# Two stacked transformer blocks: attention, convolution, Fourier, gated feed-forward, modulated norms

A Trainium2 kernel in Tile, and a series of changes to it. Each change is traced through the code, then its result is given.

The kernel keeps activations feature-major in SBUF as [128, 2, 256] slots and streams the weights of its matmuls through `Weights`, which loads chunks from DRAM ahead of use and splits each into a rounded part and a remainder on ScalarE and VectorE. `mm3` multiplies these pairs with three matmuls per weight tile into PSUM banks. `block1` runs layers that end in a layer norm, and `block2` runs a latent and a context stream with RMS norms whose scale, shift and gate come from `self.mods`. The columns of `self.mods` are computed on VectorE by jobs that `ada_plan` queues and `ada_ready` flushes, while attention and convolution run as generators beside the matmuls. The framework derives semaphores and slot reuse from the tiles each instruction reads and writes, so the order of the code fixes the order of every dependent pair.

## The inputs

The reference program's inputs, by name, type and shape:

~~~text
x: float32 [1, 256, 1024]
w_in: float32 [2, 1024, 6912]
attn_sinks: float32 [2, 8]
conv_w: float32 [2, 3, 512]
w_branch_a: float32 [2, 512, 1024]
w_branch_b: float32 [2, 512, 1024]
w_branch_c: float32 [2, 512, 1024]
w_out: float32 [2, 1024, 1024]
ln1_g: float32 [2, 1024]
ln1_b: float32 [2, 1024]
w_ffn_gate: float32 [2, 1024, 2816]
w_ffn_up: float32 [2, 1024, 2816]
w_ffn_down: float32 [2, 2816, 1024]
ln2_g: float32 [2, 1024]
ln2_b: float32 [2, 1024]
c_2: float32 [1, 1024]
ctx_2: float32 [1, 256, 1024]
c_ctx_2: float32 [1024]
w_ada_2: float32 [2, 1024, 9216]
b_ada_2: float32 [2, 9216]
g_ffn1_2: float32 [2, 1024]
w1_ffn1_2: float32 [2, 1024, 2816]
w3_ffn1_2: float32 [2, 1024, 2816]
w2_ffn1_2: float32 [2, 2816, 1024]
g_mix_2: float32 [2, 1024]
w_in_2: float32 [2, 1024, 1952]
w_dw_2: float32 [2, 31, 384]
b_dw_2: float32 [2, 384]
ln_g_conv_2: float32 [2, 384]
ln_b_conv_2: float32 [2, 384]
w_pw_conv_2: float32 [2, 384, 1024]
b_pw_conv_2: float32 [2, 1024]
g_qnorm_2: float32 [2, 384]
w_uq_2: float32 [2, 384, 768]
g_kvnorm_2: float32 [2, 256]
w_ukv_2: float32 [2, 256, 1024]
w_o_mla_2: float32 [2, 512, 1024]
w_fourier_2: float32 [2, 512, 1024]
b_fourier_2: float32 [2, 1024]
w_bgate_2: float32 [2, 1024, 3072]
b_bgate_2: float32 [2, 3072]
w_out_2: float32 [2, 1024, 1024]
g_ffn2_2: float32 [2, 1024]
w1_ffn2_2: float32 [2, 1024, 2816]
w3_ffn2_2: float32 [2, 1024, 2816]
w2_ffn2_2: float32 [2, 2816, 1024]
g_final_2: float32 [1024]
~~~

## The kernel

This version passes the check below. Parts that the changes do not touch are left out, as marked.

~~~python
import numpy as np
import concourse.bass as bass
import concourse.tile as tile
from concourse import mybir
from concourse.masks import make_identity
F32 = mybir.dt.float32
F32R = mybir.dt.float32r
BF16 = mybir.dt.bfloat16
I32 = mybir.dt.int32
AF = mybir.ActivationFunctionType
ALU = mybir.AluOpType
AX = mybir.AxisListType
PSUM = bass.MemoryType.PSUM
P = 128
D = 1024
KD = D // P
T = 256
DEPTH = 2
NHID = 22
ALPHA = (2 * DEPTH) ** 0.25
NADA = 72
BIG = 1.0e30
GROUPS = [(0, 4), (4, 10), (10, 16), (16, 22)]
PERM_HEADS = [0, 4, 1, 5, 2, 6, 3, 7]
A_Q, A_K, A_V, B_H, B_B, B_C, C_Q, C_K, C_V, G_A, G_B, G_C = 0, 4, 5, 6, 10, 14, 18, 22, 26, 30, 38, 46
W1_G1 = [A_K, A_V, A_Q, A_Q + 1, A_Q + 2, A_Q + 3, C_Q, C_Q + 1]
W1_G2 = [C_K, C_K + 1, C_Q + 2, C_K + 2, C_Q + 3, C_K + 3]
Z_A, Z_G, Z_CQ, Z_CKV, Z_KR, Z_F = 0, 3, 6, 9, 11, 12
W2_G1 = [Z_CKV, Z_CKV + 1, Z_KR, Z_CQ, Z_CQ + 1, Z_CQ + 2, Z_G, Z_A]
W2_G2 = [Z_G + 1, Z_A + 1, Z_G + 2, Z_A + 2, Z_F, Z_F + 1, Z_F + 2, Z_F + 3]
def _tiles(w):
    k, m = w.shape
    return w.reshape(k // P, P, m // P, P).transpose(0, 2, 1, 3)
def _chunks(blocks):
    a = np.concatenate(blocks, axis=0)
    n = a.shape[0]
    return a.reshape(n // 8, 8, P, P).transpose(0, 2, 1, 3).reshape(n // 8, P, 8 * P)
def _km(t, ms, ks=None):
    ks = range(t.shape[0]) if ks is None else ks
    return np.stack([t[k, m] for k in ks for m in ms])
def _mk(t, ms, ks=None):
    ks = range(t.shape[0]) if ks is None else ks
    return np.stack([t[k, m] for m in ms for k in ks])
# ... lines 44 to 46 left out
    def gu(hs):
        return np.stack([t[k, h] for h in hs for t in (tg, tu) for k in range(KD)])
    def down(hs):
        return _mk(td, range(KD), hs)
# ... lines 51 to 61 left out
def _head_cols(w, perm):
    k, m = w.shape
    return w.reshape(k, m // 64, 64)[:, perm].reshape(k, m)
def _rope_perm():
    return np.array([8, 9, 10, 11, 12, 13, 14, 15, 0, 1, 2, 3, 4, 5, 6, 7,
                     24, 25, 26, 27, 28, 29, 30, 31, 16, 17, 18, 19, 20, 21, 22, 23])
# ... lines 68 to 110 left out
def _cols(v):
    return v.reshape(-1, P).T
# ... lines 113 to 117 left out
    def add(name, a):
        nonlocal n
        parts.append(a)
        at[name] = (n, a.shape[1])
        n += a.shape[1]
# ... lines 123 to 157 left out
class Weights:
    def __init__(self, kb, dram, ahead_split, ahead_load):
        self.kb, self.dram, self.n = kb, dram, dram.shape[0]
        self.loaded = self.split = self.pos = 0
        self.raw, self.parts = {}, {}
        self.ahead_split, self.ahead_load = ahead_split, ahead_load
    def load(self, upto):
        kb = self.kb
        while self.loaded < min(upto, self.n):
            c = self.loaded
            m = 1 if c < 2 else min(kb.CPD, self.n - c)
            raw = kb.sb.tile([P, kb.CPD, 1024], F32, tag="raw", bufs=kb.NRAW, name=f"raw{c}")
# ... lines 170 to 173 left out
    def do_split(self, upto):
        kb = self.kb
        while self.split < min(upto, self.n):
            c = self.split
            self.load(c + 1)
            raw = self.raw.pop(c)
            hi = kb.sb.tile([P, 8, P], F32R, tag="wh", bufs=kb.NSPLIT, name=f"wh{c}")
            lo = kb.sb.tile([P, 8, P], F32R, tag="wl", bufs=kb.NSPLIT, name=f"wl{c}")
            f = hi.rearrange("p a b -> p (a b)")
            kb.act(f, raw, AF.Copy)
            self.last_split = kb.nc.vector.tensor_tensor(
                lo.rearrange("p a b -> p (a b)"), raw, f.bitcast(F32), ALU.subtract)
            self.parts[c] = (hi, lo)
            self.split += 1
    def get(self):
        c = self.pos
        self.pos += 1
        self.load(c + 1 + self.ahead_load)
        self.do_split(c + 1 + self.ahead_split)
        return self.parts.pop(c)
class Kernel:
    NRAW, NSPLIT, NS, NADA, CPD = 6, 6, 46, 2, 1
    def __init__(self, tc, sb, ps, aps, vec_at):
        self.tc, self.nc, self.sb, self.ps = tc, tc.nc, sb, ps
        self.aps, self.vec_at = aps, vec_at
        self.n = 0
        self.sides = []
        self.ticks = 0
        self.ada_jobs, self.ada_every, self.ada_next = [], 1.0, 0.0
        self.cur, self.cur_i = None, 8
    def act(self, out, in_, func, bias=0.0, scale=1.0, accum_out=None):
        kw = {}
        if not (isinstance(bias, float) and bias == 0.0):
            kw["bias"] = bias
        if not (isinstance(scale, float) and scale == 1.0):
            kw["scale"] = scale
        if accum_out is not None:
            kw["accum_out"] = accum_out
        self.nc.scalar.activation(out, in_, func, **kw)
    def tt(self, out, a, b, op):
        self.nc.vector.tensor_tensor(out, a, b, op)
    def stt(self, out, a, s, b, op0, op1):
        self.nc.vector.scalar_tensor_tensor(out, a, s, b, op0, op1)
    def ts(self, out, a, s1, s2, op0, op1=None):
        if op1 is None:
            self.nc.vector.tensor_scalar(out, a, s1, None, op0)
        else:
            self.nc.vector.tensor_scalar(out, a, s1, s2, op0, op1)
    def slot(self, name, r=False, shape=(P, 2, T)):
        self.n += 1
        return self.sb.tile(list(shape), F32R if r else F32, tag="s", bufs=self.NS, name=f"{name}_{self.n}")
    def small(self, name, n=2):
        self.n += 1
        return self.sb.tile([P, n], F32, tag="small", bufs=24, name=f"{name}_{self.n}")
    def bank(self, tag, name):
        self.n += 1
        return self.ps.tile([P, 2, T], F32, tag=tag, bufs={"mm": 4, "at": 2}.get(tag, 1), name=f"{name}_{self.n}")
    def vec(self, name, l=0):
        a, n = self.vec_at[(name, l)]
        return self.vecs[:, a:a + n]
# ... lines 234 to 241 left out
    def finish(self, side):
        if side in self.sides:
            self.sides.remove(side)
        for _ in side:
            pass
# ... lines 247 to 254 left out
    def wchunk(self):
        if self.cur is not None:
            self.tick()
        self.cur, self.cur_i = self.w.get(), 8
        return self.cur
    def mm(self, out, a, b, start, stop):
        self.nc.tensor.matmul(out, a, b, start=start, stop=stop)
    def mm3(self, out, a, b, start, stop):
        self.mm(out, a[0], b[0], start, False)
        self.mm(out, a[0], b[1], False, False)
        self.mm(out, a[1], b[0], False, stop)
    def split_pair(self, name, src, scale=1.0):
        hi = self.slot(name + "h", True)
        lo = self.slot(name + "l", True)
        self.split_into(hi, lo, src, scale)
        return hi, lo
    def split_into(self, hi, lo, src, scale=1.0):
        self.act(hi, src, AF.Copy, scale=scale)
        if scale == 1.0:
            self.tt(lo, src, hi.bitcast(F32), ALU.subtract)
        else:
            self.stt(lo, src, scale, hi.bitcast(F32), ALU.mult, ALU.subtract)
    def split_affine(self, hi, lo, src, bias):
        self.act(hi, src, AF.Identity, bias=bias)
        self.stt(lo, src, bias, hi.bitcast(F32), ALU.add, ALU.subtract)
    def linear(self, nm, xs, ks, done, first_outer=0, name="mm"):
        i = 0
        if first_outer:
            banks = [self.bank("mm", name) for _ in range(first_outer // 2)]
            for kk, k in enumerate(ks):
                for m in range(first_outer):
                    w = self.wtile()
                    lastk = kk == len(ks) - 1
                    self.mm3(banks[m // 2][:, m % 2, :], w, xs[k], kk == 0 and m % 2 == 0, lastk and m % 2 == 1)
            for b in range(first_outer // 2):
                done(b, banks[b], 2)
            i = first_outer
        while i < nm:
            n = min(2, nm - i)
            bank = self.bank("mm", name)
            for j in range(n):
                for kk, k in enumerate(ks):
                    w = self.wtile()
                    self.mm3(bank[:, j, :], w, xs[k], kk == 0, kk == len(ks) - 1)
            done(i // 2, bank, n)
            i += n
    def rsqrt(self, v, n=2):
        y, t = self.small("rs", n), self.small("rt", n)
        self.ts(y.bitcast(I32), v.bitcast(I32), -0.5, float(0x5F3759DF), ALU.mult, ALU.add)
        for _ in range(3):
            self.stt(t, y, -0.5, y, ALU.mult, ALU.mult)
            self.tt(t, t, v, ALU.mult)
            self.stt(y, t, 1.5, y, ALU.add, ALU.mult)
        return y
    def colsum(self, parts, tag="st"):
        n = len(parts)
        bank = self.bank(tag, "cs")
        for b in range(2):
            for j, t in enumerate(parts):
                self.nc.tensor.transpose(bank[:, b, j * P:(j + 1) * P], t[:, b * P:(b + 1) * P], self.ident)
        out = self.small("cs")
        self.nc.vector.tensor_reduce(out, bank[:, :, :n * P], AX.X, ALU.add)
        return out
    def spread(self, out, v):
        for b in range(2):
            self.nc.tensor.transpose(out[:, b * P:(b + 1) * P], v[:, b:b + 1].to_broadcast([P, P]), self.ident)
    def setup(self):
        nc, sb = self.nc, self.sb
        a = self.aps
        self.w = Weights(self, a["w"], self.NSPLIT - 2, 4)
        self.xs_raw = [self.slot("x") for _ in range(4)]
        for j in range(4):
            nc.sync.dma_start(self.xs_raw[j], a["x"][:, 2 * j:2 * j + 2, :])
        self.w.load(4)
        nv = a["vecs"].shape[1]
        self.vecs = sb.tile([P, nv], F32, name="vecs")
        self.ident = sb.tile([P, P], F32, name="ident")
        self.ones768 = sb.tile([P, P], F32, name="ones768")
        nc.gpsimd.memset(self.ones768, 1.0 / 768)
        make_identity(nc, self.ident)
        nc.scalar.dma_start(self.vecs, a["vecs"])
        self.dist = sb.tile([P, 2, 384], F32, name="dist")
        nc.scalar.dma_start(self.dist, a["dist"].rearrange("p (a b) -> p a b", a=2))
        self.rope = sb.tile([P, T], F32, name="rope")
        nc.scalar.dma_start(self.rope, a["rope"])
        self.dft_h = sb.tile([P, 1280], F32R, name="dft_h")
        self.dft_l = sb.tile([P, 1280], F32R, name="dft_l")
        self.cb = sb.tile([P, 2, D], F32, name="cb")
        nc.scalar.dma_start(self.cb[:, 0, :], a["c"].partition_broadcast(P))
        nc.scalar.dma_start(self.cb[:, 1, :], a["c_ctx"].partition_broadcast(P))
        self.mods = sb.tile([P, DEPTH, 2, NADA], F32, name="mods")
        self.convpad = sb.tile([P, 3, T + 32], F32, name="convpad")
        nc.gpsimd.memset(self.convpad, 0.0)
        self.cpad = [sb.tile([P, T + 2], F32, name=f"cpad{j}") for j in range(2)]
        for j in range(2):
            nc.gpsimd.memset(self.cpad[j], 0.0)
# ... lines 351 to 358 left out
    def ada_plan(self, l, lo, hi, every):
        self.ada_flush()
        def job(c):
            def run():
                raw = self.sb.tile([P, 1024], F32, tag="ada", bufs=self.NADA, name=f"ada{l}_{c}")
                with self.tc.issue_after(self.w.last_load.ins):
                    self.nc.sync.dma_start(raw, self.aps["w_ada"][l, c])
                for s in range(2):
                    if s == 1 and l == DEPTH - 1 and c >= 40:
                        continue
                    junk = self.sb.tile([P, 1024], BF16, tag="junk", bufs=1, name=f"junk{l}_{c}_{s}")
                    with self.tc.issue_after(self.w.last_split.ins):
                        self.nc.vector.scalar_tensor_tensor(
                            junk, raw, 1.0, self.cb[:, s, :], ALU.mult, ALU.mult,
                            accum_out=self.mods[:, l, s, c:c + 1])
            return run
        self.ada_jobs = [job(c) for c in range(lo, hi)]
        if l == 0 and lo == 0:
            self.ada_jobs.insert(0, lambda: self.act(self.cb, self.cb, AF.Silu))
        self.ada_every = every
        self.ada_next = self.ticks + every
    def ada_flush(self):
        while self.ada_jobs:
            self.ada_jobs.pop(0)()
    def ada_ready(self, l, i):
        self.ada_flush()
        for s in range(2):
            n0, n1 = 3 * i * KD, 3 * (i + 1) * KD
            if l == DEPTH - 1 and s == 1:
                n1 = min(n1, 40)
            if n1 <= n0:
                continue
            m = self.mods[:, l, s, :]
            self.tt(m[:, n0:n1], m[:, n0:n1], self.vec("b_ada_2", l)[:, n0:n1], ALU.add)
            self.mod[(s, "sh", i)] = m[:, n0:n0 + KD]
            am = self.sb.tile([P, KD], F32, tag=f"am{s}{i}", name=f"am{l}_{s}{i}")
            g = self.vec(("g_ffn1_2", "g_mix_2", "g_ffn2_2")[i], l)
            self.stt(am, m[:, n0 + KD:n0 + 2 * KD], 1.0, g, ALU.add, ALU.mult)
            self.amul[(s, i)] = am
            if n1 < n0 + 3 * KD:
                continue
            gt = m[:, n0 + 2 * KD:n1]
            if i != 1:
                hg = self.sb.tile([P, KD], F32, tag=f"hg{s}{i}", name=f"hg{l}_{s}{i}")
                self.ts(hg, gt, 0.5, None, ALU.mult)
                gt = hg
            self.hgt[(s, i)] = gt
    def layer_vectors(self, l):
        hb = self.sb.tile([P, 24], F32, tag="hbg", name=f"hbg{l}")
        self.ts(hb, self.vec("b_bgate_2", l), 0.5, None, ALU.mult)
        self.hbg = hb
        wd = self.sb.tile([P, 93], F32, tag="wdw", name=f"wdw{l}")
        self.ts(wd, self.vec("w_dw_2", l), 0.5, None, ALU.mult)
        self.wdw = wd
        lb = self.sb.tile([P, 3], F32, tag="hlb", name=f"hlb{l}")
        self.ts(lb, self.vec("ln_b_conv_2", l), 0.5, None, ALU.mult)
        self.hlb = lb
    def ffn_act(self, name, bank, tmp, j):
        s = self.slot(name + "s")
        self.act(s[:, 0, :], bank[:, 0, :], AF.Silu)
        self.tt(tmp[:, j, :], s[:, 0, :], bank[:, 1, :], ALU.mult)
    def ffn_single(self, name, xs, outer, add, before_last=lambda: None):
        mid = {}
        def gu(hs, first_outer=0):
            state = {}
            def done(i, bank, n):
                if i % 2 == 0:
                    state["t"] = self.slot(name + "m")
                self.ffn_act(name, bank, state["t"], i % 2)
                if i % 2 == 1:
                    hi, lo = self.split_pair(name + "mid", state["t"])
                    for j in range(2):
                        mid[hs[i - 1 + j]] = (hi[:, j, :], lo[:, j, :])
            self.linear(2 * len(hs), xs, range(KD), done, first_outer, name)
        def down(hs, last):
            def done(i, bank, n):
                for j in range(n):
                    add(2 * i + j, bank[:, j, :], last)
            self.linear(KD, mid, hs, done, 0, name + "d")
        g = [list(range(a, b)) for a, b in GROUPS]
        if outer == 4:
            gu(g[0], 8)
        else:
            gu(g[0][:2], 4)
            gu(g[0][2:], 4)
        gu(g[1])
        down(g[0], False)
        gu(g[2])
        down(g[1], False)
        gu(g[3])
        before_last()
        down(g[2], False)
        down(g[3], True)
    def ffn_both(self, name, us, add, ctx_done=lambda: None):
        mid = {}
        def act(hs, i, bg, bu):
            s = self.slot(name + "s")
            t = self.slot(name + "m")
            self.act(s, bg, AF.Silu)
            self.tt(t, s, bu, ALU.mult)
            mid[hs[i]] = self.split_pair(name + "mid", t)
        def prod(out, w, x, start, stop):
            f = out.rearrange("p a b -> p (a b)")
            self.mm3(f, w, tuple(p.rearrange("p a b -> p (a b)") for p in x), start, stop)
# ... lines 463 to 489 left out
        def gu(hs):
            for i in range(len(hs)):
# ... lines 492 to 495 left out
                act(hs, i, *b)
        def down(hs, last):
            apart = 5 if last else KD
            for m in range(apart):
# ... lines 500 to 527 left out
    def layer_norm_begin(self):
        self.ln = {"r": [self.slot("r") for _ in range(4)]}
    def layer_norm_add(self, m, psum, scale_x):
        ln = self.ln
        d = ln["r"][m // 2][:, m % 2, :]
        if m == 6:
            ln["r67"] = self.slot("r67")
            ln["q67"] = self.slot("q67")
        r = d if m < 6 else ln["r67"][:, m - 6, :]
        self.tt(r, scale_x, psum, ALU.add)
        g = self.nc.gpsimd
        if m == 1:
            ln["s1"] = self.slot("s1")
            g.tensor_tensor(ln["s1"][:, 0, :], ln["r"][0][:, 0, :], r, ALU.add)
        elif m < 6 and m > 1:
            g.tensor_tensor(ln["s1"][:, 0, :], ln["s1"][:, 0, :], r, ALU.add)
        if m == 5:
            sb = self.bank("at", "lns")
            self.mm(sb[:, 0, :], self.ones768, ln["s1"][:, 0, :], True, True)
            ln["s"] = self.slot("lnsb")
            self.act(ln["s"][:, 0, :], sb[:, 0, :], AF.Copy)
            for j in range(3):
                t = ln["r"][j]
                self.tt(t, t, ln["s"][:, 0:1, :].to_broadcast([P, 2, T]), ALU.subtract)
                q = self.slot("lnq")
                self.act(q, t, AF.Square)
                if j:
                    self.tt(ln["q"], ln["q"], q, ALU.add)
                else:
                    ln["q"] = q
            self.stt(ln["q"][:, 0, :], ln["q"][:, 0, :], 1e-5 * D / P, ln["q"][:, 1, :], ALU.add, ALU.add)
        if m >= 6:
            self.tt(d, r, ln["s"][:, 0, :], ALU.subtract)
            q = ln["q67"][:, m - 6, :]
            self.act(q, d, AF.Square)
            if m == 6:
                self.tt(q, q, ln["q"][:, 0, :], ALU.add)
    def layer_norm_end(self, gname, bname, l, xs, last):
        ln = self.ln
        sq = self.colsum([ln["q67"][:, j, :] for j in range(2)])
        sd = self.colsum([ln["r"][3][:, j, :] for j in range(2)], "pv")
        v, dl, d2 = self.small("v"), self.small("dl"), self.small("d2")
        self.ts(dl, sd, 1.0 / D, None, ALU.mult)
        self.stt(d2, dl, -1.0, dl, ALU.mult, ALU.mult)
        self.stt(v, sq, 1.0 / D, d2, ALU.mult, ALU.add)
        y = self.rsqrt(v)
        b = self.bank("at", "lnb")
        self.spread(b[:, 1, :], dl)
        self.spread(b[:, 0, :], y)
        g, bb = self.vec(gname, l), self.vec(bname, l)
        his = [self.slot("xh", True) for _ in range(4)] if xs is not None else None
        los = [self.slot("xl", True) for _ in range(4)] if xs is not None else None
        res = []
        for k in range(KD):
            d = ln["r"][k // 2][:, k % 2, :]
            self.tt(d, d, b[:, 1, :], ALU.subtract)
            self.stt(d, d, g[:, k:k + 1], b[:, 0, :], ALU.mult, ALU.mult)
            if xs is not None:
                hi, lo = his[k // 2][:, k % 2, :], los[k // 2][:, k % 2, :]
                self.split_affine(hi, lo, d, bb[:, k:k + 1])
                xs.append((hi, lo))
            if k % 2 == 0:
                res.append(self.slot("res"))
            f = 1.0 if last else ALPHA
            self.nc.gpsimd.tensor_scalar(res[k // 2][:, k % 2, :], d, bb[:, k:k + 1], f, ALU.add, ALU.mult)
        self.ln = None
        return res
    def softmax_step(self, kind, h, logits, cols, l):
        d = self.dist[:, kind, :]
        n = 8 * kind + h
        slope = 2.0 ** (-8.0 * (n + 1) / 16)
        scale = 0.125
        z = self.slot("z").rearrange("p a b -> p (a b)")[:, :384]
        self.stt(z, d, -slope / scale, logits, ALU.mult, ALU.add)
        mx, nb, sm, rc = self.small("mx"), self.small("nb"), self.small("sm"), self.small("rc")
        self.nc.vector.tensor_reduce(mx[:, 0:1], z[:, :P], AX.X, ALU.max)
        self.nc.vector.tensor_reduce(mx[:, 1:2], z[:, P:], AX.X, ALU.max)
        if kind == 0:
            sink = self.vec("sinks", l)[:, h:h + 1]
            self.ts(nb, mx, scale, sink, ALU.mult, ALU.max)
            self.ts(nb, nb, -1.0, None, ALU.mult)
        else:
            self.ts(nb, mx, -scale, None, ALU.mult)
        self.act(z[:, :P], z[:, :P], AF.Exp, bias=nb[:, 0:1], scale=scale, accum_out=sm[:, 0:1])
        self.act(z[:, P:], z[:, P:], AF.Exp, bias=nb[:, 1:2], scale=scale, accum_out=sm[:, 1:2])
        if kind == 0:
            es = self.small("es")
            self.act(es, nb, AF.Exp, bias=sink)
            self.tt(sm, sm, es, ALU.add)
        self.nc.vector.reciprocal(rc, sm)
        self.act(z[:, :P], z[:, :P], AF.Copy, scale=rc[:, 0:1])
        self.act(z[:, P:], z[:, P:], AF.Copy, scale=rc[:, 1:2])
        return z
    def attn1(self, kind, l, heads, q, k, v, out):
        ps, pts, pv = {}, {}, {}
        n = len(heads)
        for s in range(n + 3):
            if s < n:
                h, qt, p0, kt = heads[s][:4]
                lg = self.bank("at", "lg").rearrange("p a b -> p (a b)")[:, :384]
                qa, ka = q[qt][p0:p0 + 64, :], k[kt][p0:p0 + 64, :]
                self.mm(lg[:, :P], qa[:, :P], ka[:, :P], True, True)
                self.mm(lg[:, P:], qa[:, P:], ka, True, True)
                ps[s] = self.softmax_step(kind, h, lg, 384, l)
            if 0 <= s - 2 < n:
                z = ps.pop(s - 2)
                pt = self.bank("st", "pt").rearrange("p a b -> p (a b)")[:, :384]
                for c, (a, b) in enumerate(((0, 0), (P, 0), (2 * P, 0))):
                    self.nc.tensor.transpose(pt[:, c * P:(c + 1) * P], z[:, a:a + P], self.ident)
                t = self.slot("pts").rearrange("p a b -> p (a b)")[:, :384]
                self.act(t, pt, AF.Copy)
                pts[s - 2] = t
            if 0 <= s - 3 < n:
                i = s - 3
                vc, ot, op = heads[i][4:]
                t = pts.pop(i)
                if i % 2 == 0:
                    pv[0] = self.bank("pv", "pv")[:, 0, :]
                o = pv[0][op:op + 64, :]
                self.mm(o, v[0][:, vc:vc + 64], t[:, :T], True, False)
                self.mm(o[:, P:], v[1][:, vc:vc + 64], t[:, 2 * P:], False, True)
                if i % 2 == 1:
                    self.split_into(out[0][ot // 2][:, ot % 2, :], out[1][ot // 2][:, ot % 2, :], pv[0])
            yield
# ... lines 652 to 726 left out
        def gb(i, bank, n):
            got.extend(bank[:, j, :] for j in range(2))
            while len(got) >= 3:
                conv(st.setdefault("j", 0), *got[:3])
                st["j"] += 1
                del got[:3]
        self.linear(12, xs, range(KD), gb, 0, "b")
        gates = []
        def gg(i, bank, n):
            t = self.slot("gate")
            self.act(t, bank, AF.Tanh, scale=0.5)
            gates.append(t)
# ... lines 739 to 773 left out
        def wo(i, bank, n):
            for j in range(n):
                self.layer_norm_add(2 * i + j, bank[:, j, :], xa[(2 * i + j) // 2][:, j, :])
        self.linear(KD, ms, range(KD), wo, 0, "wo")
    def block1(self):
# ... lines 779 to 788 left out
        for l in range(DEPTH):
# ... lines 790 to 792 left out
            self.layer_norm_begin()
            def add(m, psum, last, xa=xa):
                x = xa[m // 2][:, m % 2, :]
                if last:
                    self.layer_norm_add(m, psum, x)
                else:
                    self.tt(x, x, psum, ALU.add)
            last = l == DEPTH - 1
            self.ffn_single("f", xs, 4, add, self.ctx_first if last else lambda: None)
            xs = None if last else []
            xa = self.layer_norm_end("ln2_g", "ln2_b", l, xs, last)
            if l == 0:
                self.setup_late()
        return xa
    def rms_begin(self, s):
        self.rms[s] = {"n": 0}
    def rms_add(self, s, h, last=False):
        r = self.rms[s]
        q = self.slot("sq")
        self.act(q[:, 0, :], h, AF.Square)
        if last:
            r["last"] = q[:, 0, :]
        elif r["n"] == 0:
            r["q"] = q[:, 0, :]
        else:
            self.nc.gpsimd.tensor_tensor(r["q"], r["q"], q[:, 0, :], ALU.add)
        r["n"] += 1
    def rms_end(self, s, nfeat, eps=1e-6, tag="pv"):
        r = self.rms.pop(s)
        st = self.colsum([r[x] for x in ("q", "last") if x in r])
        v = self.small("v")
        self.ts(v, st, 1.0 / nfeat, eps, ALU.mult, ALU.add)
        y = self.rsqrt(v)
        b = self.bank(tag, "rsb")[:, 0, :]
        self.spread(b, y)
        return b
    def ada_apply(self, s, i, h, b, hi, lo):
        am, sh = self.amul[(s, i)], self.mod[(s, "sh", i)]
        for k in range(KD):
            t = self.slot("an")
            self.stt(t[:, 0, :], h[k // 2][:, k % 2, :], am[:, k:k + 1], b, ALU.mult, ALU.mult)
            self.split_affine(hi[k], lo[k], t[:, 0, :], sh[:, k:k + 1])
    def rms_all(self, s):
        self.rms_begin(s)
        for k in range(KD):
            self.rms_add(s, self.h[s][k // 2][:, k % 2, :], k == KD - 1)
    def pair_operands(self, name):
        hs = [self.slot(name + "h", True) for _ in range(4)]
        ls = [self.slot(name + "l", True) for _ in range(4)]
        return [t[:, j, :] for t in hs for j in range(2)], [t[:, j, :] for t in ls for j in range(2)]
    def both_operands(self, name):
        hs = [self.slot(name + "h", True) for _ in range(KD)]
        ls = [self.slot(name + "l", True) for _ in range(KD)]
        return hs, ls
    def ffn2_add(self, i, h, track):
        def add(s, m, psum, last):
            x = h[s][m // 2][:, m % 2, :]
            self.stt(x, psum, self.hgt[(s, i)][:, m:m + 1], x, ALU.mult, ALU.add)
            if last and s in track:
                self.rms_add(s, x, m == KD - 1)
        return add
    def low_norm(self, name, src, nk, g, nfeat, key):
        self.rms[key] = {"n": 0}
        for k in range(nk):
            self.rms_add(key, src[k], k == nk - 1)
        yield
        b = self.rms_end(key, nfeat, tag="pv")
        out = []
        for k in range(nk):
            if k % 2 == 0:
                hi, lo = self.slot(name + "h", True), self.slot(name + "l", True)
            t = self.slot(name + "t")
            self.stt(t[:, 0, :], src[k], g[:, k:k + 1], b, ALU.mult, ALU.mult)
# ... lines 866 to 869 left out
    def copy(self, i, out, in_):
        if i % 2:
            self.act(out, in_, AF.Copy)
        else:
            self.nc.vector.tensor_copy(out, in_)
# ... lines 875 to 890 left out
    def key_rope(self, src, kt, lat):
        if lat:
            r = self.slot("kr")
            self.rope_rows(r[:, 0:1, :], src)
            src = r
        for t in kt:
            self.nc.vector.tensor_copy(t[64:96, :, :], src[64:96, 0:1, :].to_broadcast([32, 2, T]))
    def rope_rows(self, out, src):
# ... lines 899 to 901 left out
        t = self.slot("rp")
        self.tt(t[64:96, :n, :], src[96:128, :, :], s, ALU.mult)
        self.tt(out[64:96, :, :], src[64:96, :, :], c, ALU.mult)
        self.tt(out[64:96, :, :], out[64:96, :, :], t[64:96, :n, :], ALU.add)
    def key_nope(self, j, psum, kt):
        self.copy(j, kt[j][0:64, 0, :], psum[0:64, :])
        self.copy(j + 1, kt[j][0:64, 1, :], psum[64:128, :])
    def attn2(self, q, keys, vals, out):
        nk = len(keys)
        scale = 96.0 ** -0.5
        n = 16
        ps, pts, pv = {}, {}, {}
        for s in range(n + 3):
            if s < n:
                h, qb = divmod(s, 2)
                lg = self.bank("at", "lg2")
                qa = q[h // 2][0:96, h % 2, qb * P:(qb + 1) * P]
                for c in range(nk):
                    self.mm(lg[:, c, :], qa, keys[c][h // 2][0:96, h % 2, :], True, True)
                lf = lg.rearrange("p a b -> p (a b)")[:, :nk * T]
                mx, nb, sm, rc = self.small("mx", 1), self.small("nb", 1), self.small("sm", 1), self.small("rc", 1)
                self.nc.vector.tensor_reduce(mx, lf, AX.X, ALU.max)
                self.ts(nb, mx, -scale, None, ALU.mult)
                p = self.slot("p2").rearrange("p a b -> p (a b)")[:, :nk * T]
                self.act(p, lf, AF.Exp, bias=nb, scale=scale, accum_out=sm)
                self.nc.vector.reciprocal(rc, sm)
                self.act(p, p, AF.Copy, scale=rc)
                ps[s] = p
            if 0 <= s - 2 < n:
                p = ps.pop(s - 2)
                pt = self.bank("st", "pt2").rearrange("p a b -> p (a b)")[:, :nk * T]
                for c in range(2 * nk):
                    self.nc.tensor.transpose(pt[:, c * P:(c + 1) * P], p[:, c * P:(c + 1) * P], self.ident)
                t = self.slot("pts2").rearrange("p a b -> p (a b)")[:, :nk * T]
                self.act(t, pt, AF.Copy)
                pts[s - 2] = t
            if 0 <= s - 3 < n:
# ... lines 939 to 941 left out
                if i % 4 == 0:
                    pv[0] = self.bank("pv", "pv2")[:, 0, :]
                r = 64 * (h % 2)
                o = pv[0][r:r + 64, qb * P:(qb + 1) * P]
                for c in range(2 * nk):
                    self.mm(o, vals[c][:, 64 * h:64 * h + 64], t[:, c * P:(c + 1) * P], c == 0, c == 2 * nk - 1)
                if i % 4 == 3:
                    j = i // 4
                    self.split_into(out[0][j // 2][:, j % 2, :], out[1][j // 2][:, j % 2, :], pv[0])
            if s % 2:
                yield
    def conv_side(self, l, out):
        acc = [self.slot("cva") for _ in range(2)]
        a = [acc[0][:, 0, :], acc[0][:, 1, :], acc[1][:, 0, :]]
        for tap in range(31):
            for j in range(3):
                x = self.convpad[:, j, tap + 1:tap + 1 + T]
                w = self.wdw[:, 3 * tap + j:3 * tap + j + 1]
                if tap == 0:
                    self.ts(a[j], x, w, self.vec("b_dw_2", l)[:, j:j + 1], ALU.mult, ALU.add)
                else:
                    self.stt(a[j], x, w, a[j], ALU.mult, ALU.add)
            if tap % 2:
                yield
        q = [self.slot("cvq") for _ in range(2)]
        self.tt(q[0][:, 0, :], a[0], a[1], ALU.add)
        st = self.colsum([q[0][:, 0, :], a[2]])
        mu = self.small("mu")
        self.ts(mu, st, 1.0 / 384, None, ALU.mult)
        yield
        b = self.bank("st", "cmu")[:, 0, :]
        self.spread(b, mu)
        for j in range(3):
            self.tt(a[j], a[j], b, ALU.subtract)
        self.act(q[0], acc[0], AF.Square)
        self.act(q[1][:, 0, :], acc[1][:, 0, :], AF.Square)
        yield
        self.tt(q[0][:, 0, :], q[0][:, 0, :], q[0][:, 1, :], ALU.add)
        st = self.colsum([q[0][:, 0, :], q[1][:, 0, :]])
        v = self.small("v")
        self.ts(v, st, 1.0 / 384, 1e-6, ALU.mult, ALU.add)
        y = self.rsqrt(v)
        yield
        b = self.bank("st", "crs")[:, 0, :]
        self.spread(b, y)
        g, lb = self.vec("ln_g_conv_2", l), self.vec("ln_b_conv_2", l)
        for j in range(3):
            self.stt(a[j], a[j], g[:, j:j + 1], b, ALU.mult, ALU.mult)
            th = q[j // 2][:, j % 2, :]
            self.act(th, a[j], AF.Tanh, bias=self.hlb[:, j:j + 1], scale=0.5)
            self.ts(a[j], a[j], lb[:, j:j + 1], None, ALU.add)
            self.stt(a[j], th, 1.0, a[j], ALU.add, ALU.mult)
            if j % 2 == 0:
                hi, lo = self.slot("cvh", True), self.slot("cvl", True)
            self.split_into(hi[:, j % 2, :], lo[:, j % 2, :], a[j], 0.5)
            out.append((hi[:, j % 2, :], lo[:, j % 2, :]))
        yield
    def fourier_side(self, z, out):
        c1 = (self.dft_h[:, 0:T], self.dft_l[:, 0:T])
        def c2(part, tb):
            a = T + (2 * part + tb) * T
            return self.dft_h[:, a:a + T], self.dft_l[:, a:a + T]
# ... lines 1004 to 1024 left out
    def mixer2(self, l, s, us, h, kctx, vctx, before_out):
# ... lines 1026 to 1029 left out
        def conv_in(j, tg, ta):
            t = self.slot("tg")
            self.act(t[:, 0, :], tg, AF.Tanh, scale=0.5)
            self.stt(self.convpad[:, j, 16:16 + T], t[:, 0, :], 1.0, ta, ALU.add, ALU.mult)
# ... lines 1034 to 1051 left out
        def g2(i, bank, n):
            if i < 2:
                conv_in(i + 1, bank[:, 0, :], bank[:, 1, :])
            else:
                zf.append(self.split_pair("zf", bank))
# ... lines 1057 to 1105 left out
        for i in range(12):
            bank = self.bank("mm", "br2")
            for j in range(2):
                m, b = divmod(2 * i + j, 3)
                nk = len(ops[b])
                for k in range(nk):
                    self.mm3(bank[:, j, :], self.wtile(), ops[b][k], k == 0, k == nk - 1)
            for j in range(2):
                m, b = divmod(2 * i + j, 3)
                g = gates[i][:, j, :]
                bb = bias[b][:, m:m + 1] if bias[b] is not None else 0.0
                if b == 0:
                    if m % 2 == 0:
                        cur["t"] = self.slot("mg2")
                    self.stt(cur["t"][:, m % 2, :], bank[:, j, :], bb, g, ALU.add, ALU.mult)
                else:
                    self.stt(g, bank[:, j, :], bb, g, ALU.add, ALU.mult)
                    t = cur["t"][:, m % 2, :]
                    self.tt(t, t, g, ALU.add)
                if b == 2 and m % 2 == 1:
                    hi, lo = self.split_pair("mg2", cur["t"], 0.5)
                    for jj in range(2):
                        ms.append((hi[:, jj, :], lo[:, jj, :]))
        gates.clear()
        def wo(i, bank, n):
            for j in range(n):
                m = 2 * i + j
                x = h[m // 2][:, m % 2, :]
                self.stt(x, bank[:, j, :], self.hgt[(s, 1)][:, m:m + 1], x, ALU.mult, ALU.add)
                self.rms_add(s, x, m == KD - 1)
        before_out()
        self.rms_begin(s)
        self.linear(KD, ms, range(KD), wo, 0, "wo2")
        return kt, vs
    def ctx_keys(self, l, us):
        kt = [self.slot("ktc") for _ in range(4)]
        src = []
        def done(i, bank, n):
            t = self.slot("lowc")
            self.copy(i, t[:, :n, :], bank[:, :n, :])
            src.append(t)
        self.linear(3, us, range(KD), done, 0, "zc")
        us.clear()
        self.key_rope(src[1][:, 0:1, :], kt, False)
        self.lows = {}
        for _ in self.low_norm("ckvc", [src[0][:, k, :] for k in range(2)], 2, self.vec("g_kvnorm_2", l), 256, "ckv"):
            pass
        xs = self.lows["ckv"]
        vs = self.kv_values(xs)
        for hp in range(4):
            b = self.bank("mm", "knc")
            for k in range(2):
                self.mm3(b[:, 0, :], self.wtile(), xs[k], k == 0, k == 1)
            self.key_nope(hp, b[:, 0, :], kt)
        self.lows = {}
        return kt, vs
    def ctx_first(self):
        self.rms, self.lows = {}, {}
        h = [self.slot("hc") for _ in range(4)]
        for j in range(4):
            self.nc.sync.dma_start(h[j], self.aps["ctx"][:, 2 * j:2 * j + 2, :])
        self.mod, self.amul, self.hgt = {}, {}, {}
        self.ada_ready(0, 0)
        self.h = [None, h]
        self.u = self.both_operands("u")
        self.rms_all(1)
        self.norm_both(1, 0)
    def norm_both(self, s, i):
        self.ada_apply(s, i, self.h[s], self.rms_end(s, D), *([t[:, s, :] for t in x] for x in self.u))
    def normed(self, s, i):
        hi, lo = self.pair_operands("w")
        self.ada_apply(s, i, self.h[s], self.rms_end(s, D), hi, lo)
        return list(zip(hi, lo))
    def block2(self, h_lat):
        self.h[0] = h_lat
        h = self.h
        for l in range(DEPTH):
            last = l == DEPTH - 1
            if l == 0:
                self.rms_all(0)
            self.norm_both(0, 0)
            us = list(zip(*self.u))
            self.u = None
            for s in range(2):
                self.rms_begin(s)
            got = {}
            self.ada_plan(l, 24, 72, 1.25)
            def ctx_done():
                self.ada_ready(l, 1)
                self.ada_ready(l, 2)
                got["c"] = self.normed(1, 1)
            self.ffn_both(f"a{l}", us, self.ffn2_add(0, h, (0, 1)), ctx_done)
            del us
            self.layer_vectors(l)
            def lat_norm():
                got["x"] = self.normed(0, 1)
            if not last:
                kctx, vctx = self.mixer2(l, 1, got.pop("c"), h[1], None, None, lat_norm)
            else:
                lat_norm()
                kctx, vctx = self.ctx_keys(l, got.pop("c"))
            def ctx_norm():
                self.u = self.both_operands("u")
                self.norm_both(1, 2)
            self.mixer2(l, 0, got.pop("x"), h[0], kctx, vctx, (lambda: None) if last else ctx_norm)
            del kctx, vctx
            if not last:
                self.ada_plan(1, 0, 24, 2.4)
                self.norm_both(0, 2)
                us = list(zip(*self.u))
                self.u = None
                def next_ctx():
                    self.ada_ready(1, 0)
                    self.u = self.both_operands("u")
                    self.norm_both(1, 0)
                for s in range(2):
                    self.rms_begin(s)
                self.ffn_both(f"b{l}", us, self.ffn2_add(2, h, (0, 1)), next_ctx)
                del us
            else:
                us = self.normed(0, 2)
                add = self.ffn2_add(2, h, (0,))
                self.rms_begin(0)
                self.ffn_single("c", us, 2, lambda m, psum, last: add(0, m, psum, last))
        b = self.rms_end(0, D)
        g = self.vec("g_final_2", 0)
        for k in range(KD):
            if k % 2 == 0:
                t = self.slot("out")
            self.stt(t[:, k % 2, :], h[0][k // 2][:, k % 2, :], g[:, k:k + 1], b, ALU.mult, ALU.mult)
            self.nc.sync.dma_start(self.aps["out"][:, k, :], t[:, k % 2, :])
def build(tc, aps, vec_at):
    with tc.tile_pool(name="sb", bufs=1) as sb, tc.tile_pool(name="ps", bufs=1, space=PSUM) as ps:
        kb = Kernel(tc, sb, ps, aps, vec_at)
        kb.setup()
        kb.ada_plan(0, 0, 24, 9.0)
        h = kb.block1()
        kb.block2(h)
def _feature_major(a):
    return np.ascontiguousarray(a.T.reshape(KD, P, T).transpose(1, 0, 2))
def kernel(**inputs):
# ... lines 1247 to 1267 left out
    for name, a in arrays.items():
        aps[name[3:-5]] = nc.dram_tensor(name, a.shape, mybir.dt.from_np(a.dtype), kind="ExternalInput").ap()
    aps["out"] = nc.dram_tensor("out_0_dram", (P, KD, T), F32, kind="ExternalOutput").ap()
# ... lines 1271 to 1276 left out
~~~

## The check

Each version is built for the chip and then run in the instruction-level simulator with its race detector on. The run must end, and the outputs must be finite and agree with the reference within bounds. A version can fail by a data race (a PSUM bank conflict among them), a semaphore race, a deadlock, NaN or inf, wrong values, a read of memory that it has not written, or a refusal by the build. The simulator fills memory that was never written with NaN and refuses most reads of bytes that still belong to an earlier tile. Tile gives a tile its slot at its first write; tiles of one tag take their slots in the order in which the code first writes them, while other ready work may be reordered; a deadlock over slots is found when the kernel is built.

## Change 1, to the kernel above

~~~diff
--- before.py
+++ after.py
@@ -552,10 +552,9 @@
                 q = self.slot("lnq")
                 self.act(q, t, AF.Square)
                 if j:
-                    self.tt(ln["q"], ln["q"], q, ALU.add)
+                    g.tensor_tensor(ln["q"], ln["q"], q, ALU.add)
                 else:
                     ln["q"] = q
-            self.stt(ln["q"][:, 0, :], ln["q"][:, 0, :], 1e-5 * D / P, ln["q"][:, 1, :], ALU.add, ALU.add)
         if m >= 6:
             self.tt(d, r, ln["s"][:, 0, :], ALU.subtract)
             q = ln["q67"][:, m - 6, :]
~~~

The accumulation of squares into ln["q"] moves from VectorE to GpSimd, and the scalar_tensor_tensor that followed it at m == 5 is removed. Two things are to be checked: whether the squares in both ln["q"][:, 0, :] and ln["q"][:, 1, :] reach ln["q67"] before layer_norm_end sums it, and whether the epsilon of 1e-5 is part of v when rsqrt reads it.

After the loop over j at m == 5, `ln["q"][:, 0, :]` holds the squares of blocks 0, 2 and 4, and `ln["q"][:, 1, :]` those of blocks 1, 3 and 5. The removed `scalar_tensor_tensor` was the instruction that added half 1 into half 0. At m == 6 the code still has the single line `self.tt(q, q, ln["q"][:, 0, :], ALU.add)`, which reads half 0 only. `layer_norm_end` sums `ln["q67"]`, which now contains blocks 0, 2, 4, 6 and 7. Half 1 is accumulated on GpSimd and then goes unused, so `sq` covers five blocks of eight.

The same removed line carried `1e-5 * D / P`, which is 8e-5 per partition and 1e-5 of `v` after the sum over 128 partitions and the factor 1.0 / D. In `layer_norm_end`, `v` is `sq` / D plus `d2`, and `rsqrt(v)` follows directly, so no epsilon reaches it.

The lost blocks outweigh the lost epsilon. For blocks of equal energy `v` falls to 5/8, `y` rises by about 1.26, and the layer norm output is too large.

Verdict: it gives wrong values.

Result: the version gave wrong values.

~~~text
output 0 (1, 256, 1024): relative error 2.889e-01 (under 2e-2 is asked for); farthest at (0, 90, 486): -12.206266403198242 for 6.573237419128418
~~~

## Change 2, to the kernel above

~~~diff
--- before.py
+++ after.py
@@ -552,16 +552,16 @@
                 q = self.slot("lnq")
                 self.act(q, t, AF.Square)
                 if j:
-                    self.tt(ln["q"], ln["q"], q, ALU.add)
+                    g.tensor_tensor(ln["q"], ln["q"], q, ALU.add)
                 else:
                     ln["q"] = q
-            self.stt(ln["q"][:, 0, :], ln["q"][:, 0, :], 1e-5 * D / P, ln["q"][:, 1, :], ALU.add, ALU.add)
         if m >= 6:
             self.tt(d, r, ln["s"][:, 0, :], ALU.subtract)
             q = ln["q67"][:, m - 6, :]
             self.act(q, d, AF.Square)
             if m == 6:
-                self.tt(q, q, ln["q"][:, 0, :], ALU.add)
+                g.tensor_tensor(q, q, ln["q"][:, 0, :], ALU.add)
+                g.tensor_tensor(q, q, ln["q"][:, 1, :], ALU.add)
     def layer_norm_end(self, gname, bname, l, xs, last):
         ln = self.ln
         sq = self.colsum([ln["q67"][:, j, :] for j in range(2)])
@@ -570,6 +570,7 @@
         self.ts(dl, sd, 1.0 / D, None, ALU.mult)
         self.stt(d2, dl, -1.0, dl, ALU.mult, ALU.mult)
         self.stt(v, sq, 1.0 / D, d2, ALU.mult, ALU.add)
+        self.ts(v, v, 1e-5, None, ALU.add)
         y = self.rsqrt(v)
         b = self.bank("at", "lnb")
         self.spread(b[:, 1, :], dl)
@@ -832,10 +833,11 @@
             t = self.slot("an")
             self.stt(t[:, 0, :], h[k // 2][:, k % 2, :], am[:, k:k + 1], b, ALU.mult, ALU.mult)
             self.split_affine(hi[k], lo[k], t[:, 0, :], sh[:, k:k + 1])
-    def rms_all(self, s):
+    def norm_now(self, s, i, h, hi, lo):
         self.rms_begin(s)
         for k in range(KD):
-            self.rms_add(s, self.h[s][k // 2][:, k % 2, :], k == KD - 1)
+            self.rms_add(s, h[k // 2][:, k % 2, :], k == KD - 1)
+        self.ada_apply(s, i, h, self.rms_end(s, D), hi, lo)
     def pair_operands(self, name):
         hs = [self.slot(name + "h", True) for _ in range(4)]
         ls = [self.slot(name + "l", True) for _ in range(4)]
@@ -925,7 +927,7 @@
                 p = self.slot("p2").rearrange("p a b -> p (a b)")[:, :nk * T]
                 self.act(p, lf, AF.Exp, bias=nb, scale=scale, accum_out=sm)
                 self.nc.vector.reciprocal(rc, sm)
-                self.act(p, p, AF.Copy, scale=rc)
+                self.ts(p, p, rc, None, ALU.mult)
                 ps[s] = p
             if 0 <= s - 2 < n:
                 p = ps.pop(s - 2)
@@ -953,16 +955,19 @@
     def conv_side(self, l, out):
         acc = [self.slot("cva") for _ in range(2)]
         a = [acc[0][:, 0, :], acc[0][:, 1, :], acc[1][:, 0, :]]
-        for tap in range(31):
-            for j in range(3):
-                x = self.convpad[:, j, tap + 1:tap + 1 + T]
+        n = 0
+        for j in range(3):
+            u = self.convpad[:, j, :]
+            bd = self.vec("b_dw_2", l)[:, j:j + 1]
+            for tap in range(31):
                 w = self.wdw[:, 3 * tap + j:3 * tap + j + 1]
                 if tap == 0:
-                    self.ts(a[j], x, w, self.vec("b_dw_2", l)[:, j:j + 1], ALU.mult, ALU.add)
+                    self.ts(a[j], u[:, 1:1 + T], w, bd, ALU.mult, ALU.add)
                 else:
-                    self.stt(a[j], x, w, a[j], ALU.mult, ALU.add)
-            if tap % 2:
-                yield
+                    self.stt(a[j], u[:, tap + 1:tap + 1 + T], w, a[j], ALU.mult, ALU.add)
+                n += 1
+                if n % 6 == 0:
+                    yield
         q = [self.slot("cvq") for _ in range(2)]
         self.tt(q[0][:, 0, :], a[0], a[1], ALU.add)
         st = self.colsum([q[0][:, 0, :], a[2]])
@@ -1132,9 +1137,7 @@
                 m = 2 * i + j
                 x = h[m // 2][:, m % 2, :]
                 self.stt(x, bank[:, j, :], self.hgt[(s, 1)][:, m:m + 1], x, ALU.mult, ALU.add)
-                self.rms_add(s, x, m == KD - 1)
         before_out()
-        self.rms_begin(s)
         self.linear(KD, ms, range(KD), wo, 0, "wo2")
         return kt, vs
     def ctx_keys(self, l, us):
@@ -1168,10 +1171,9 @@
         self.ada_ready(0, 0)
         self.h = [None, h]
         self.u = self.both_operands("u")
-        self.rms_all(1)
         self.norm_both(1, 0)
     def norm_both(self, s, i):
-        self.ada_apply(s, i, self.h[s], self.rms_end(s, D), *([t[:, s, :] for t in x] for x in self.u))
+        self.norm_now(s, i, self.h[s], *([t[:, s, :] for t in x] for x in self.u))
     def normed(self, s, i):
         hi, lo = self.pair_operands("w")
         self.ada_apply(s, i, self.h[s], self.rms_end(s, D), hi, lo)
@@ -1181,15 +1183,14 @@
         h = self.h
         for l in range(DEPTH):
             last = l == DEPTH - 1
-            if l == 0:
-                self.rms_all(0)
             self.norm_both(0, 0)
             us = list(zip(*self.u))
             self.u = None
             for s in range(2):
                 self.rms_begin(s)
             got = {}
-            self.ada_plan(l, 24, 72, 1.25)
+            if not last:
+                self.ada_plan(0, 24, 72, 1.25)
             def ctx_done():
                 self.ada_ready(l, 1)
                 self.ada_ready(l, 2)
@@ -1197,6 +1198,8 @@
             self.ffn_both(f"a{l}", us, self.ffn2_add(0, h, (0, 1)), ctx_done)
             del us
             self.layer_vectors(l)
+            if not last:
+                self.ada_plan(1, 0, 24, 4.5)
             def lat_norm():
                 got["x"] = self.normed(0, 1)
             if not last:
@@ -1210,20 +1213,20 @@
             self.mixer2(l, 0, got.pop("x"), h[0], kctx, vctx, (lambda: None) if last else ctx_norm)
             del kctx, vctx
             if not last:
-                self.ada_plan(1, 0, 24, 2.4)
+                self.ada_ready(1, 0)
+                self.ada_plan(1, 24, 72, 1.25)
                 self.norm_both(0, 2)
                 us = list(zip(*self.u))
                 self.u = None
                 def next_ctx():
-                    self.ada_ready(1, 0)
                     self.u = self.both_operands("u")
                     self.norm_both(1, 0)
-                for s in range(2):
-                    self.rms_begin(s)
-                self.ffn_both(f"b{l}", us, self.ffn2_add(2, h, (0, 1)), next_ctx)
+                self.ffn_both(f"b{l}", us, self.ffn2_add(2, h, ()), next_ctx)
                 del us
             else:
-                us = self.normed(0, 2)
+                hi, lo = self.pair_operands("w")
+                self.norm_now(0, 2, h[0], hi, lo)
+                us = list(zip(hi, lo))
                 add = self.ffn2_add(2, h, (0,))
                 self.rms_begin(0)
                 self.ffn_single("c", us, 2, lambda m, psum, last: add(0, m, psum, last))
~~~

Layer-norm square sums move to GpSimd, several RMS sums are gathered in norm_now, conv_side runs one channel block after another, one attn2 scaling moves to VectorE, and the ada_plan calls are rescheduled. Two things are to be checked: whether every rms_end finds self.rms filled from the final h of its stream, and whether each ada_ready finds its self.mods columns computed and replaces no modulation entry still needed.

`norm_now` calls `rms_begin(s)`, eight `rms_add` over `h` and then `rms_end`, so sum and use stand together. `ctx_norm` reaches it for (1, 2) after `mixer2` on stream 1 has returned, and (0, 2) follows `mixer2` on stream 0, so `wo` needs no sums. `next_ctx` runs in the hook where the kernel above already took stream 1's finished sum, so `ffn2_add(2, h, ())` tracks none. `normed` still consumes the sums of `ffn2_add(0, h, (0, 1))`, and the last `rms_end(0, D)` those begun before `ffn_single`.

`ada_plan(1, 0, 24, 4.5)` queues 24 jobs before the mixers, and `ada_ready(1, 0)` starts with `ada_flush`. `ada_plan(1, 24, 72, 1.25)` then queues 48, flushed by `ada_ready(1, 1)` in layer 1. For s == 1 the jobs stop at column 40, and `ada_ready` clips `n1` to 40. `ada_ready(1, 0)` replaces only entries with i == 0, whose layer 0 readers are all earlier; the next feed-forward reads `hgt[(s, 2)]`.

In the layer norm, unfolded halves are each added once at m == 6, and `v` gets 1e-5 once.

Verdict: it passes the check.

Result: the version passed the check.

## Change 3, on top of change 2

~~~diff
--- before.py
+++ after.py
@@ -192,7 +192,7 @@
         self.do_split(c + 1 + self.ahead_split)
         return self.parts.pop(c)
 class Kernel:
-    NRAW, NSPLIT, NS, NADA, CPD = 6, 6, 46, 2, 1
+    NRAW, NSPLIT, NS, NADA, CPD = 3, 5, 50, 2, 2
     def __init__(self, tc, sb, ps, aps, vec_at):
         self.tc, self.nc, self.sb, self.ps = tc, tc.nc, sb, ps
         self.aps, self.vec_at = aps, vec_at
@@ -306,18 +306,13 @@
             self.tt(t, t, v, ALU.mult)
             self.stt(y, t, 1.5, y, ALU.add, ALU.mult)
         return y
-    def colsum(self, parts, tag="st"):
-        n = len(parts)
-        bank = self.bank(tag, "cs")
+    def colsum(self, out, col, parts):
         for b in range(2):
-            for j, t in enumerate(parts):
-                self.nc.tensor.transpose(bank[:, b, j * P:(j + 1) * P], t[:, b * P:(b + 1) * P], self.ident)
-        out = self.small("cs")
-        self.nc.vector.tensor_reduce(out, bank[:, :, :n * P], AX.X, ALU.add)
-        return out
+            for j, (t, w) in enumerate(parts):
+                self.mm(out[:, col + b:col + b + 1], t[:, b * P:(b + 1) * P], w, j == 0, j == len(parts) - 1)
     def spread(self, out, v):
         for b in range(2):
-            self.nc.tensor.transpose(out[:, b * P:(b + 1) * P], v[:, b:b + 1].to_broadcast([P, P]), self.ident)
+            self.mm(out[:, b * P:(b + 1) * P], v[:, b:b + 1].to_broadcast([P, P]), self.ident, True, True)
     def setup(self):
         nc, sb = self.nc, self.sb
         a = self.aps
@@ -329,6 +324,11 @@
         nv = a["vecs"].shape[1]
         self.vecs = sb.tile([P, nv], F32, name="vecs")
         self.ident = sb.tile([P, P], F32, name="ident")
+        self.ones = sb.tile([P, 4], F32, name="ones")
+        nc.vector.memset(self.ones[:, 0:1], 1.0 / D)
+        nc.vector.memset(self.ones[:, 1:2], 1.0 / D - 1.0 / 768)
+        nc.vector.memset(self.ones[:, 2:3], 1.0)
+        nc.vector.memset(self.ones[:, 3:4], 1.0 / T)
         self.ones768 = sb.tile([P, P], F32, name="ones768")
         nc.gpsimd.memset(self.ones768, 1.0 / 768)
         make_identity(nc, self.ident)
@@ -564,15 +564,16 @@
                 g.tensor_tensor(q, q, ln["q"][:, 1, :], ALU.add)
     def layer_norm_end(self, gname, bname, l, xs, last):
         ln = self.ln
-        sq = self.colsum([ln["q67"][:, j, :] for j in range(2)])
-        sd = self.colsum([ln["r"][3][:, j, :] for j in range(2)], "pv")
+        st = self.bank("st", "lnst")[:, 0, :]
+        one = self.ones[:, 0:1]
+        self.colsum(st, 0, [(ln["r"][3][:, j, :], one) for j in range(2)])
+        self.colsum(st, 2, [(ln["q67"][:, j, :], one) for j in range(2)])
         v, dl, d2 = self.small("v"), self.small("dl"), self.small("d2")
-        self.ts(dl, sd, 1.0 / D, None, ALU.mult)
-        self.stt(d2, dl, -1.0, dl, ALU.mult, ALU.mult)
-        self.stt(v, sq, 1.0 / D, d2, ALU.mult, ALU.add)
-        self.ts(v, v, 1e-5, None, ALU.add)
+        self.nc.vector.tensor_copy(dl, st[:, 0:2])
+        self.tt(d2, dl, dl, ALU.mult)
+        self.stt(v, st[:, 2:4], 1e-5, d2, ALU.add, ALU.subtract)
         y = self.rsqrt(v)
-        b = self.bank("at", "lnb")
+        b = self.bank("pv", "lnb")
         self.spread(b[:, 1, :], dl)
         self.spread(b[:, 0, :], y)
         g, bb = self.vec(gname, l), self.vec(bname, l)
@@ -616,8 +617,8 @@
             self.act(es, nb, AF.Exp, bias=sink)
             self.tt(sm, sm, es, ALU.add)
         self.nc.vector.reciprocal(rc, sm)
-        self.act(z[:, :P], z[:, :P], AF.Copy, scale=rc[:, 0:1])
-        self.act(z[:, P:], z[:, P:], AF.Copy, scale=rc[:, 1:2])
+        self.ts(z[:, :P], z[:, :P], rc[:, 0:1], None, ALU.mult)
+        self.ts(z[:, P:], z[:, P:], rc[:, 1:2], None, ALU.mult)
         return z
     def attn1(self, kind, l, heads, q, k, v, out):
         ps, pts, pv = {}, {}, {}
@@ -820,9 +821,10 @@
         r["n"] += 1
     def rms_end(self, s, nfeat, eps=1e-6, tag="pv"):
         r = self.rms.pop(s)
-        st = self.colsum([r[x] for x in ("q", "last") if x in r])
+        st = self.bank("st", "rst")[:, 0, :]
+        self.colsum(st, 0, [(r[x], self.ones[:, 2:3]) for x in ("q", "last") if x in r])
         v = self.small("v")
-        self.ts(v, st, 1.0 / nfeat, eps, ALU.mult, ALU.add)
+        self.ts(v, st[:, 0:2], 1.0 / nfeat, eps, ALU.mult, ALU.add)
         y = self.rsqrt(v)
         b = self.bank(tag, "rsb")[:, 0, :]
         self.spread(b, y)
@@ -968,23 +970,24 @@
                 n += 1
                 if n % 6 == 0:
                     yield
-        q = [self.slot("cvq") for _ in range(2)]
-        self.tt(q[0][:, 0, :], a[0], a[1], ALU.add)
-        st = self.colsum([q[0][:, 0, :], a[2]])
+        one = self.ones[:, 2:3]
+        st = self.bank("st", "cst")[:, 0, :]
+        self.colsum(st, 0, [(x, one) for x in a])
         mu = self.small("mu")
-        self.ts(mu, st, 1.0 / 384, None, ALU.mult)
+        self.ts(mu, st[:, 0:2], 1.0 / 384, None, ALU.mult)
         yield
         b = self.bank("st", "cmu")[:, 0, :]
         self.spread(b, mu)
         for j in range(3):
             self.tt(a[j], a[j], b, ALU.subtract)
+        q = [self.slot("cvq") for _ in range(2)]
         self.act(q[0], acc[0], AF.Square)
         self.act(q[1][:, 0, :], acc[1][:, 0, :], AF.Square)
         yield
-        self.tt(q[0][:, 0, :], q[0][:, 0, :], q[0][:, 1, :], ALU.add)
-        st = self.colsum([q[0][:, 0, :], q[1][:, 0, :]])
+        st = self.bank("st", "cst2")[:, 0, :]
+        self.colsum(st, 0, [(q[0][:, 0, :], one), (q[0][:, 1, :], one), (q[1][:, 0, :], one)])
         v = self.small("v")
-        self.ts(v, st, 1.0 / 384, 1e-6, ALU.mult, ALU.add)
+        self.ts(v, st[:, 0:2], 1.0 / 384, 1e-6, ALU.mult, ALU.add)
         y = self.rsqrt(v)
         yield
         b = self.bank("st", "crs")[:, 0, :]
~~~

Column sums and spreads become matmuls, with self.ones for the sums, attn1's softmax scaling moves to VectorE, and the weight and slot buffer counts change. Two things are to be checked: whether sums started one after another in one "st" bank all keep their values until read, and whether three two-chunk "raw" buffers and five splits serve the lookahead of load and do_split without a circular wait.

`layer_norm_end` opens one "st" bank, and `colsum` fills columns 0 and 1, then 2 and 3. Each column is a closed group of two matmuls before the next start. The Trainium skill's page "PSUM — Partial Sum Buffer" states that a start clears written bits over the bank but leaves the data. A closed column receives no later accumulation, so `st[:, 0:2]` and `st[:, 2:4]` read complete sums. `rms_end` and `conv_side` likewise read their two columns before any `yield`, so no second "st" tile opens in between. `spread` yields the sum over k of v[k] · ident[k, n], which is v[n].

`setup` loads chunks 0, 1 and {2, 3} into three "raw" tiles. `get` for chunk 0 opens {4, 5} in chunk 0's slot, and split 0 needs only its own tile and a free split slot. For even c from 2 on, {c + 4, c + 5} takes the slot of the tile ending at chunk c - 1, while splits already reach c + 2. Split c + 3 takes the slot of chunk c - 2, which `wtile` or `wchunk` replaced one `get` earlier; where `ffn_both` keeps weight tiles in `ws`, the s == 0 pass still reads them after that, but it needs only splits already made, of at most four chunks. No wait closes a circle.

Verdict: it passes the check.

Result: the version passed the check.

## Change 4, on top of change 2

~~~diff
--- before.py
+++ after.py
@@ -616,8 +616,8 @@
             self.act(es, nb, AF.Exp, bias=sink)
             self.tt(sm, sm, es, ALU.add)
         self.nc.vector.reciprocal(rc, sm)
-        self.act(z[:, :P], z[:, :P], AF.Copy, scale=rc[:, 0:1])
-        self.act(z[:, P:], z[:, P:], AF.Copy, scale=rc[:, 1:2])
+        self.ts(z[:, :P], z[:, :P], rc[:, 0:1], None, ALU.mult)
+        self.ts(z[:, P:], z[:, P:], rc[:, 1:2], None, ALU.mult)
         return z
     def attn1(self, kind, l, heads, q, k, v, out):
         ps, pts, pv = {}, {}, {}
@@ -1189,8 +1189,7 @@
             for s in range(2):
                 self.rms_begin(s)
             got = {}
-            if not last:
-                self.ada_plan(0, 24, 72, 1.25)
+            self.ada_plan(l, 24, 72, 1.25)
             def ctx_done():
                 self.ada_ready(l, 1)
                 self.ada_ready(l, 2)
@@ -1198,8 +1197,6 @@
             self.ffn_both(f"a{l}", us, self.ffn2_add(0, h, (0, 1)), ctx_done)
             del us
             self.layer_vectors(l)
-            if not last:
-                self.ada_plan(1, 0, 24, 4.5)
             def lat_norm():
                 got["x"] = self.normed(0, 1)
             if not last:
~~~

The final probability scaling in softmax_step moves to VectorE, ada_plan(l, 24, 72, 1.25) runs in both layers, and the ada_plan(1, 0, 24, 4.5) call is removed. Two things are to be checked: whether self.mods[:, 1, :, 0:24] is written before ada_ready(1, 0) reads it, and whether layer 1's columns from 24 up hold complete products, with b_ada_2 added once, when they are used.

The columns of `self.mods` are written by the jobs of `ada_plan`, through `accum_out=self.mods[:, l, s, c:c + 1]`. Up to the end of the layer 0 mixers the plans are `ada_plan(0, 0, 24, 9.0)` in `build` and `ada_plan(l, 24, 72, 1.25)` with l == 0, so their jobs write `self.mods[:, 0, ...]`. The removed call was the one that queued layer 1's columns 0 to 23. After `mixer2` on stream 0 comes `self.ada_ready(1, 0)`. Its `ada_flush` finds the list empty, because `ctx_done` has flushed it. With s == 0, `n0` == 0 and `n1` == 24, `self.tt(m[:, n0:n1], ...)` then reads 24 columns that no job has filled. The version fails at this read.

Layer 1's columns from 24 up are planned twice, after `ada_ready(1, 0)` and again at the top of layer 1, where `ada_plan` first flushes the old jobs. `b_ada_2` is added in `ctx_done`, once and after both passes, so this is repeated work only. It also lies behind the failing read.

Verdict: it reads memory that it has not written, or goes out of bounds.

Result: the version read memory that it had not written, or went out of bounds.

~~~text
RuntimeError: Attempt to read data for sbuf tensor mods_95 (id: 22) accessed memory that's uninitialized
~~~
